# A change to a kernel

A Trainium2 kernel in raw Bass. Each change is traced through the code before it is run; then its result is given, and at the end why.

## The inputs

From the reference program:

~~~python
D_MODEL = 2048
BATCH = 1
SEQ = 256
DEPTH = 1
CHUNK = 64
MIX_WIDTH = D_MODEL
POOL_WIDTH = MIX_WIDTH // 2
POOL_WINDOWS = (2, 4, 8, 16)
POOL_GROUP = POOL_WIDTH // len(POOL_WINDOWS)
HGRN_WIDTH = MIX_WIDTH - POOL_WIDTH
HGRN_HEAD_DIM = 128
HGRN_HEADS = HGRN_WIDTH // HGRN_HEAD_DIM
IN_WIDTH = POOL_WIDTH + 4 * HGRN_WIDTH
D_FF = 4 * D_MODEL
EPS = 1e-6
GRID_W = 64
CTX_LEN = 256
N_MIXERS = 3
N_MOD = 6
NEG_INF = -1e30
D_FF_2 = 5632
FFN_CONV = 3
CHUNK_2 = 128
A_WIDTH = 2 * D_MODEL
A_GROUPS = 16
NA_HEADS = 16
NA_HEAD_DIM = D_MODEL // NA_HEADS
NA_KH_MAX = 8
NA_KW = 16
RNN_WIDTH = D_MODEL
RNN_HEADS = 16
RNN_HEAD_DIM = RNN_WIDTH // RNN_HEADS
RNN_CONV = 4
RG_C = 8.0
N_A_LAYERS = (DEPTH + N_MIXERS - 1) // N_MIXERS
N_B_LAYERS = (DEPTH + N_MIXERS - 2) // N_MIXERS
N_C_LAYERS = (DEPTH + N_MIXERS - 3) // N_MIXERS
_drawn_inputs = setup_inputs
def setup_inputs(seed=0):
    out = dict(first_inputs(seed))
    for name, value in second_inputs(seed + 1).items():
        if name != "x":
            out[name + "_2"] = value
    return out
def setup_inputs(seed=0):
    import zlib
    import numpy as np
    out = dict(_drawn_inputs(seed))
    spreads = {}
    factors = {'pool_b': 4.947,
     'ada_b_2': 2.673,
     'ffn_conv_b_2': 7.666,
     'a_g_v_2': 3.61,
     'a_b_s_2': 2.764}
    for name, (base, spread) in spreads.items():
        noise = np.random.default_rng([zlib.crc32(name.encode()), seed]).standard_normal(out[name].shape)
        drawn = base * np.exp(spread * noise) if base else spread * noise
        out[name] = jnp.asarray(drawn.astype(out[name].dtype))
    for name, factor in factors.items():
        out[name] = (out[name] * factor).astype(out[name].dtype)
    return out
~~~

## The kernel

This version passes the check below. Parts that the changes do not touch are left out, as marked.

~~~python
import concourse.bass as bass
from concourse import mybir
from contextlib import ExitStack
F32 = mybir.dt.float32
F32R = mybir.dt.float32r
I32 = mybir.dt.int32
ACT = mybir.ActivationFunctionType
ALU = mybir.AluOpType
AX = mybir.AxisListType
P = 128
T = 256
D = 2048
KT = D // P
NC = 512
MT = NC // P
UK = 2
UW = UK * NC
RING = 4
# ... lines 19 to 34 left out
G_MLP = 14
G_AV = G_MLP + 32
G_AU = G_AV + 8
G_FF = G_AU + 16
G_FT = G_FF + 24
G_DT = G_FT + 6
GROUPS = G_DT + 4
DTU = 6
UNITS = GU * G_DT + 4 * DTU
VECS = 6
ADA_PER_GROUP = 4
ADA_PER_VEC = 32
H_A, H_F = 16, 24
S_X, S_MIX, S_X1, S_MLP, S_X2, S_ATT, S_END = range(7)
# ... lines 49 to 55 stand in the diff
def units_of(j):
    return DTU if j >= G_DT else GU
def ada_tile(j, i):
    if j in (G_AV - 1, G_AV):
        return None
    if j > G_AV:
        j -= 2
    if not G_MLP <= j < G_MLP + VECS * 8:
# ... lines 64 to 66 left out
def build(nc, xt, wstream, astream, adab, gains, rows, gvrow, cwp, bsp, wsT, poolw, poolp, lbl, masks, corr,
          eye_in, out):
    ctx = ExitStack()
    with ctx:
        ctx.enter_context(nc.sbuf_tensor("slab", [P, SPAN // 4], F32))
# ... lines 72 to 80 left out
        sem = lambda n: ctx.enter_context(nc.semaphore(n))
        KB = 1024
        raw = place("raw", region(16 * KB), [P, RING, UW])
        whi = place("whi", region(16 * KB), [P, RING, UW], F32R)
        wlo = place("wlo", region(16 * KB), [P, RING, UW], F32R)
        xs = place("xs", region(32 * KB), [P, KT, 2 * T], F32R)
# ... lines 87 to 94 left out
        xn = place("xn", o_t, [P, 3, 2, T])
# ... lines 96 to 98 left out
        t1 = place("t1", o_t + 6 * KB, [P, 2, NC])
# ... lines 100 to 141 left out
        mod = place("mod", region(VECS * 64), [P, VECS, KT])
        part = place("part", region(VECS * 128), [P, VECS, 2, KT])
        geff = place("geff", region(64), [P, KT])
        asum = place("asum", region(64), [P, KT])
        eye_back = place("eye_back", region(512), [P, P])
        eye = place("eye", region(512), [P, P])
# ... lines 148 to 155 left out
        msum = place("msum", region(32), [P, 2, 3])
        var = place("var", region(64), [P, 7, 2])
        sd = place("sd", region(64), [P, 7, 2])
        rs = place("rs", region(64), [P, 7, 2])
# ... lines 160 to 167 left out
        bank = [ctx.enter_context(nc.psum_tensor(f"bank{i}", [P, NC], F32)) for i in range(4)]
        mis = [ctx.enter_context(nc.psum_tensor(f"mis{i}", [P, NC], F32)) for i in range(4)]
# ... lines 170 to 184 left out
        lo_ready = sem("lo_ready")
        unit_used = sem("unit_used")
        bank_free = sem("bank_free")
# ... lines 188 to 205 left out
        gx_ready = sem("gx_ready")
        x_new = sem("x_new")
        ss_ready = sem("ss_ready")
        var_ready = sem("var_ready")
# ... lines 210 to 215 stand in the diff
        rsb_made = sem("rsb_made")
        rsb_ready = sem("rsb_ready")
        xs_hi = sem("xs_hi")
        xs_lo = sem("xs_lo")
# ... lines 220 to 225 stand in the diff
        mix_hi = sem("mix_hi")
        mix_lo = sem("mix_lo")
        h_sg = sem("h_sg")
        h_ff = sem("h_ff")
# ... lines 230 to 256 left out
        dve_step = sem("dve_step")
# ... lines 258 to 260 left out
        def same_bank_before(hf, it):
            if it >= 3:
                return item(hf, it - 2)
            return item(0, ITEMS - 3 + it) if hf else None
# ... lines 265 to 271 stand in the diff
            return ap.rearrange("p (a t) -> p a t", a=2)
        def sum_bank(j, b):
            if j < G_FF:
                return bank[2 * (j % 2) + b]
            return (bank, mis)[j % 2][b]
        def evac_at(j):
            if j == G_DT:
                return first_unit(j) + 10
# ... lines 280 to 282 left out
        def _(sp):
            def unit(n):
                if n >= RING:
                    sp.wait_ge(lo_ready, n - RING + 1)
# ... lines 287 to 363 left out
        def _(pe):
            def feature_unit(kt0, n, first, last, pb, second=None, middle=None):
                pe.wait_ge(lo_ready, n + 1)
                slot = n % RING
                for k in range(UK):
                    if middle and k:
                        middle()
                    if second and k:
                        pe.wait_ge(*second)
                    for m in range(MT):
                        o = bank[pb + m // 2][:, (m % 2) * T:(m % 2 + 1) * T]
                        c = slice(k * NC + m * P, k * NC + (m + 1) * P)
                        h, l = xs[:, kt0 + k, 0:T], xs[:, kt0 + k, T:2 * T]
                        st = first and k == 0 and m % 2 == 0
                        sp_ = last and k == UK - 1
                        pe.matmul(o, whi[:, slot, c], h, start=st, stop=False, skip_group_check=True)
# ... lines 380 to 390 stand in the diff
                        pe.matmul(banks[m][:, :], whi[:, slot, c], xs[:, kt0 + k, :], start=first and k == 0, stop=False,
                                  skip_group_check=True)
                    for k in range(UK):
                        c = slice(k * NC + m * P, k * NC + (m + 1) * P)
                        mm = pe.matmul(banks[m][:, 0:T], wlo[:, slot, c], xs[:, kt0 + k, 0:T], start=False,
                                       stop=last and k == UK - 1, skip_group_check=True)
                mm.then_inc(unit_used, 1)
            def token_unit(src, kt0, n, first, last, banks, second=None, middle=None):
                pe.wait_ge(lo_ready, n + 1)
                slot = n % RING
                for k in range(UK):
                    if middle and k:
                        middle()
                    if second and k:
                        pe.wait_ge(*second)
                    c = slice(k * NC, (k + 1) * NC)
                    for b in range(2):
# ... lines 408 to 412 left out
                        mm = pe.matmul(o, h, wlo[:, slot, c], start=False, stop=last and k == UK - 1)
                mm.then_inc(unit_used, 1)
            def token_half(src, kt0, n, last, o, b):
                slot = n % RING
                h = slice(b * P, (b + 1) * P)
                l = slice(T + b * P, T + (b + 1) * P)
                for k in range(UK):
# ... lines 420 to 422 left out
                    mm = pe.matmul(o, src[:, kt0 + k, h], wlo[:, slot, c], start=False, stop=last and k == UK - 1)
                return mm
            def last_unit(src, kt0, n, banks):
                pe.wait_ge(lo_ready, n + 1)
                token_half(src, kt0, n, True, banks[0], 0).then_inc(half_ready, 1)
                token_half(src, kt0, n, True, banks[1], 1).then_inc(unit_used, 1)
            def group(j, src, token=True, wait=None, between=None, by_halves=False, second=None, middle=None):
                n, units = first_unit(j), units_of(j)
                if j >= 2:
                    pe.wait_ge(bank_free, 2 * j if j == G_FF else 2 * j - 2)
                for u in range(units):
                    if wait:
                        pe.wait_ge(*wait(u))
                    if by_halves and u == units - 1:
                        last_unit(src, UK * u, n + u, [sum_bank(j, b)[:, :] for b in range(2)])
# ... lines 438 to 445 stand in the diff
                    if between:
                        between(u)
# ... lines 448 to 462 stand in the diff
                            src = x[:, b, (2 * i + k) * P:(2 * i + k + 1) * P]
# ... lines 464 to 469 stand in the diff
                    if z < 2:
                        return (xs_lo, 8 * z + u + 1) if u else (piece_lo, z + 1)
                    return (xs_lo, 16 + 7 * (z - 2) + u) if u else (tile_lo, 2 * (z - 2) + 1)
# ... lines 473 to 483 stand in the diff
                for m in range(MT):
                    for b in range(2):
                        mm = pe.transpose(mis[pair + m // 2][:, (m % 2) * T + b * P:(m % 2) * T + (b + 1) * P],
                                          t1[:, b, m * P:(m + 1) * P], eye[:, :])
                    if m % 2:
                        mm.then_inc(tr_done, 1)
            def level(hf, it):
                m, b = LEVELS[it - 1], mis[it % 2]
# ... lines 492 to 494 left out
                if m == P:
                    for h in range(4):
                        mm = pe.matmul(b[:, h * P:(h + 1) * P], kk[:, h * T:h * T + P], qe[:, h * T + P:(h + 1) * T],
                                       start=True, stop=True)
                else:
                    pe.wait_ge(h_both, hf * (len(LEVELS) - 1) + it)
                    for h in range(4):
                        k = slice(h * P, (h + 1) * P)
                        mm = pe.matmul(b[:, k].rearrange("p (n m) -> p n m", m=m), kc[:, it % 2, k],
                                       halves(qe[:, h * T:(h + 1) * T], m)[:, :, 1, :], start=True, stop=True)
                mm.then_inc(h_sc, 1)
            def diagonal(hf):
# ... lines 507 to 509 left out
                for s in range(8):
                    h, tt = s // 2, s % 2
                    mm = pe.matmul(mis[2 + tt][:, h * P:(h + 1) * P], kk[:, h * T + tt * P:h * T + (tt + 1) * P],
                                   qq[:, 4 * hf + h, tt * P:(tt + 1) * P], start=True, stop=True)
                mm.then_inc(h_sc, 1)
            def turn():
                pe.wait_ge(h_evac, 2 * ITEMS)
                pe.wait_ge(bank_free, 12)
                for c in range(2):
                    mm = pe.matmul(mis[c][:, :], eye_back[:, :], vv[:, 1, c * NC:(c + 1) * NC], start=True, stop=True)
                mm.then_inc(h_turn, 1)
            def weigh():
                pe.wait_ge(h_turned, 2)
                for hh in range(HEADS):
# ... lines 524 to 528 left out
                    mm = pe.matmul(mis[2 + hf][:, c], sc[:, hf, 1, h, :], v[1], start=False, stop=True)
# ... lines 530 to 540 left out
            def heads_to_features(hf):
                pe.wait_ge(h_y, hf + 1)
                pe.wait_ge(mix_t, 4)
                for hh in range(4 * hf, 4 * hf + 4):
                    for b in range(2):
                        mm = pe.transpose(mis[hh // 2][:, (hh % 2) * T + b * P:(hh % 2) * T + (b + 1) * P],
# ... lines 547 to 549 left out
            def busy(times, operand):
                for _ in range(times):
                    pe.matmul(mis[3][:, 0:P], operand[:, :], operand[:, :], start=True, stop=True)
            def rs_row():
                pe.wait_ge(rsw_ready, 1)
                for b in range(2):
                    mm = pe.matmul(mis[3][:, b * P:(b + 1) * P], rsw[:, b, :], eye[:, :], start=True, stop=True)
# ... lines 557 to 565 left out
            for j in range(G_OUT):
                def between(u, j=j):
                    if (j, u) == (0, 7):
                        rs_row()
                    if (j, u) in work:
                        hf, it = work[(j, u)]
                        level(hf, it) if it else diagonal(hf)
                    if (j, u) == (6, 1):
                        turn()
                    if (j, u) == (6, 3):
                        weigh()
                    if (j, u) == (8, 5):
                        pool()
                    if (j, u) == (9, 6):
                        heads_to_features(0)
                group(j, xs, token=j in (4, 5, 8, 9), wait=normed(0), between=between,
                      second=None if j else (xs_lo, 1), middle=None if j else entering(0))
            for i in range(2 * GU):
                g, u = i // (GU // 2) % 2, i % (GU // 2) + i // GU * (GU // 2)
                if u == 0:
                    pe.wait_ge(bank_free, 2 * (G_OUT + g) - 2)
# ... lines 587 to 590 left out
            for g in (2, 3):
                group(G_OUT + g, hs, by_halves=g == 3)
            pe.wait_ge(mix_lo, 8)
            busy(12, eye)
            enter(1)
            for q in range(4):
# ... lines 597 to 609 stand in the diff
                        if g == 0 and u == 2:
# ... lines 611 to 620 stand in the diff
                    pe.wait_ge(tok_ready, H_A + g)
                for b in range(2):
                    for s in range(2):
                        mm = pe.matmul(mis[b][:, s * T:(s + 1) * T], ws[:, 2 * g + s, :], vs[:, b, s * T:(s + 1) * T],
                                       start=True, stop=True)
                mm.then_inc(mixs_ready, 1)
            for half in range(2):
                for p in range(4):
                    g = 4 * half + p
                    def between(u, p=p, g=g):
                        if u == 2 and p:
                            pe.wait_ge(hid_lo, 2 * (H_A + g - 1))
                            hidden_to_features(H_A + g - 1, 2)
                        if u == 4:
                            if not g:
                                pe.wait_ge(ws_arrived, 16 * 8)
                            spatial(g)
                    group(G_AU + 8 * half + p, xs, wait=normed(2), between=between)
                for g in range(4):
                    def between(u, g=g):
                        if g == 0 and u == 2:
                            pe.wait_ge(hid_lo, 2 * (H_A + 4 * half + 3))
# ... lines 643 to 649 stand in the diff
                for p in range(ups):
                    group(G_FF + 12 * c + p, xs, token=False, wait=normed(3),
                          between=entering(3) if c == 0 and p == 0 else None,
                          second=None if c or p else (tile_lo, 4))
                if c < 2:
                    for g in range(4):
                        group(G_FF + 12 * c + ups + g, hs, wait=lambda u: (hid_lo, 2 * (H_F + 4 * c) + u + 1))
            hid = lambda u: (hid_lo, 2 * (H_F + 8) + u + 1)
            for i in range(2 * DTU):
                g, u = (i // 4 % 2, i % 4) if i < 8 else ((i - 8) // 2, 4 + i % 2)
                j = G_DT + g
                if u == 0:
                    pe.wait_ge(bank_free, 2 * j - 2)
                pe.wait_ge(*hid(u))
                token_unit(hs, UK * u, first_unit(G_DT) + i, u == 0, u == DTU - 1, [sum_bank(j, b) for b in range(2)])
            group(G_DT + 2, hs, wait=hid)
            j = G_DT + 3
            pe.wait_ge(bank_free, 2 * j - 2)
            for u in range(2):
                token_unit(hs, UK * u, first_unit(j) + u, u == 0, False, [sum_bank(j, b) for b in range(2)])
            for u in range(2, DTU):
                pe.wait_ge(lo_ready, first_unit(j) + u + 1)
                mm = token_half(hs, UK * u, first_unit(j) + u, u == DTU - 1, sum_bank(j, 0)[:, :], 0)
# ... lines 673 to 676 left out
        def _(act):
            steps, cells, squares = [0], [0], [0]
            def link(ins):
                ins.then_inc(act_step, 1)
                steps[0] += 1
                act.wait_ge(act_step, steps[0])
# ... lines 683 to 690 left out
            def split(n):
                if n >= UNITS:
                    return
                slot = n % RING
                act.wait_ge(raw_arrived[slot], 16 * (n // RING + 1))
                if n >= RING:
                    act.wait_ge(unit_used, n - RING + 1)
                act.activation(whi[:, slot, :], raw[:, slot, :], ACT.Copy).then_inc(hi_ready, 1)
            def body(j, evac, after=None, done=0, last=True):
                units = units_of(j)
# ... lines 701 to 708 left out
                act.activation(cell(), one[:, :], ACT.Sqrt)
            def sums_read(s):
                act.activation(cell(), one[:, :], ACT.Copy).then_inc(ss_ready, 1)
            def root(s):
                act.wait_ge(var_ready, s + 1)
                act.activation(sd[:, s, :], var[:, s, :], ACT.Sqrt, bias=eps[:, :], scale=1.0 / D
                               ).then_inc(sd_ready, 1)
            def feature_tmp(z, i):
                act.wait_ge(xt_done, 8 * z + i + 1)
                if i == 2:
                    act.wait_ge(tile_lo, 2 * (z - 2) + 2)
                elif i > 2:
                    act.wait_ge(xs_lo, 16 + 7 * (z - 2) + i - 2)
                for k in range(2):
                    t = 2 * i + k
                    ins = act.activation(t1[:, i % 2, k * T:(k + 1) * T], mis[i % 4][:, k * T:(k + 1) * T], ACT.Identity,
                                         scale=geff[:, t:t + 1], bias=mod[:, 2 * (z - 2), t:t + 1])
                ins.then_inc(tm_ready, 1)
            def scaled_features(z, j, after):
                for i in range(8):
                    act.wait_ge(xt_done, 8 * z + i + 1)
                    for k in range(2):
                        t = 2 * i + k
                        ins = act.activation(xs[:, t, 0:T], mis[bank_of(z, i, k)][:, k * T:(k + 1) * T], ACT.Copy,
                                             scale=gain[:, z, t:t + 1])
                        if (i, k) == (0, 0):
                            ins.then_inc(piece_hi, 1)
                    ins.then_inc(xs_hi, 1)
# ... lines 737 to 765 stand in the diff
                    act.activation(hs[:, tile + 2 * m:tile + 2 * m + 2, 0:T], tiles(mis[pair + m][:, :]), ACT.Copy
                                   ).then_inc(hid_hi, 1)
            def prep(hf):
                act.wait_ge(bank_free, 4 * hf + 4)
# ... lines 770 to 799 left out
            def mix_heads(i):
                act.wait_ge(h_tr, i + 1)
                for k in range(2):
                    hh = 2 * i + k
                    ins = act.activation(hs[:, 8 + hh, 0:T], mis[i][:, k * T:(k + 1) * T], ACT.Copy,
                                         scale=pp[:, 2, hh:hh + 1])
# ... lines 806 to 1061 left out
        def _(dve):
            steps = [0]
            def link(ins):
                ins.then_inc(dve_step, 1)
                steps[0] += 1
                dve.wait_ge(dve_step, steps[0])
            def split(n):
                if n >= UNITS:
                    return
                slot = n % RING
                dve.wait_ge(hi_ready, n + 1)
                dve.tensor_tensor(wlo[:, slot, :], raw[:, slot, :], whi[:, slot, :].bitcast(F32), ALU.subtract
                                  ).then_inc(lo_ready, 1)
# ... lines 1075 to 1081 left out
            def body(j, evac, after=None, done=0, keep_back=0, before=None):
                units = units_of(j)
# ... lines 1084 to 1094 left out
            def ada_take(v, behind):
                dve.wait_ge(ada_used, (v + 1) * ADA_PER_VEC)
                dve.wait_ge(lo_ready, behind + 1)
                link(dve.tensor_tensor(asum[:, :], part[:, v, 0, :], part[:, v, 1, :], ALU.add))
                dve.tensor_tensor(mod[:, v, :], asum[:, :], ab[:, v, :], ALU.add).then_inc(mod_ready, 1)
            def variance(s, w, parts=None):
                dve.wait_ge(ss_ready, s + 1)
                dve.tensor_reduce(var[:, s, :], ssq[:, s, :, 0:w] if parts is None else parts, AX.X, ALU.add
                                  ).then_inc(var_ready, 1)
            def inverse(s):
                dve.wait_ge(sd_ready, s + 1)
                dve.reciprocal(rs[:, s, :], sd[:, s, :]).then_inc(rs_ready, 1)
                dve.wait_ge(rs_ready, s + 1)
# ... lines 1108 to 1113 stand in the diff
                ins.then_inc(xn_ready, 1)
            def normed_sum(s, c, w):
                for b in range(2):
                    o = x[:, b, c:c + w]
                    ins = dve.scalar_tensor_tensor(out=o, in0=acc[:, b, c:c + w], scalar=rs[:, s, b:b + 1], in1=o,
                                                   op0=ALU.mult, op1=ALU.add)
# ... lines 1120 to 1128 stand in the diff
                                  xs[:, 2 * i:2 * i + 2, 0:T].bitcast(F32), ALU.subtract).then_inc(xs_lo, 1)
            def scaled_lo(z, i):
                for k in range(2):
                    t = 2 * i + k
                    if (i, k) == (0, 0):
                        dve.wait_ge(piece_hi, z + 1)
                    else:
                        dve.wait_ge(xs_hi, 8 * z + i + 1)
                    ins = dve.scalar_tensor_tensor(out=xs[:, t, T:2 * T], in0=mis[bank_of(z, i, k)][:, k * T:(k + 1) * T],
                                                   scalar=gain[:, z, t:t + 1], in1=xs[:, t, 0:T].bitcast(F32),
                                                   op0=ALU.mult, op1=ALU.subtract)
# ... lines 1140 to 1160 stand in the diff
                    c = slice(tile + 2 * m, tile + 2 * m + 2)
                    dve.tensor_tensor(hs[:, c, T:2 * T], tiles(mis[pair + m][:, :]), hs[:, c, 0:T].bitcast(F32),
                                      ALU.subtract).then_inc(hid_lo, 1)
            def prep(hf):
                dve.wait_ge(h_sg, hf + 1)
# ... lines 1166 to 1219 left out
            def pooled(part):
# ... lines 1221 to 1234 left out
                for g, w in enumerate(WINDOWS):
                    s = (sa, sb_)[g % 2]
                    o = uu[:, 2 * g:2 * g + 2, PAD:]
                    ins = dve.scalar_tensor_tensor(out=o, in0=s[:, 2 * g:2 * g + 2, PAD:], scalar=1.0 / w, in1=o,
# ... lines 1239 to 1263 left out
            def norm_heads(hf):
# ... lines 1265 to 1267 left out
                for b in range(2):
                    o = oo[:, b, hf * NC:(hf + 1) * NC].rearrange("p (h e) -> p h e", e=HD)
                    ins = dve.tensor_tensor(o, o, hv[:, b, h4].rearrange("p (h o) -> p h o", o=1).to_broadcast([P, 4, HD]),
                                            ALU.mult)
                ins.then_inc(h_y, 1)
            def heads_lo(i):
                dve.wait_ge(mix_hi, 5 + i)
                for k in range(2):
                    hh = 2 * i + k
                    ins = dve.scalar_tensor_tensor(out=hs[:, 8 + hh, T:2 * T], in0=mis[i][:, k * T:(k + 1) * T],
# ... lines 1278 to 1280 left out
            def bounds():
# ... lines 1282 to 1285 left out
                dve.tensor_tensor(lb2[:, 1, :], lb2[:, 1, :], lbm[:, :], ALU.subtract).then_inc(lb_s, 1)
                dve.wait_ge(lb_s, 2)
                link(dve.tensor_tensor(lbm[:, :], lb2[:, 0, :], lb2[:, 1, :], ALU.add))
                link(dve.reciprocal(lbm[:, :], lbm[:, :]))
                link(dve.tensor_tensor(lbt[:, :], lb2[:, 0, :], lbm[:, :], ALU.mult))
                link(dve.tensor_scalar(oml[:, :], lbt[:, :], -1.0, 1.0, ALU.mult, ALU.add))
            dve.memset(ones[:, :], 1.0)
            dve.memset(eps[:, :], EPS)
            dve.memset(one[:, :], 1.0).then_inc(cst, 1)
# ... lines 1295 to 1301 stand in the diff
            def scaled_out(j):
                dve.wait_ge(rsb_ready, 1)
                dve.wait_ge(bank_free, 2 * j)
                dve.wait_ge(unit_used, evac_at(j))
                f = rsb[:, :].rearrange("p (o t) -> p o t", o=1).to_broadcast([P, 2, T])
                for b in range(2):
                    dve.tensor_tensor(dsts[j](b), tiles(bank[2 * (j % 2) + b][:, :]), f, ALU.mult).then_inc(bank_free, 1)
# ... lines 1309 to 1356 left out
            def take_mix(g):
                j = G_OUT + g
                for b in range(2):
# ... lines 1360 to 1362 left out
                    dve.tensor_tensor(acc[:, b, g * NC:(g + 1) * NC], bank[2 * (j % 2) + b][:, :],
                                      gmix[:, g * NC:(g + 1) * NC], ALU.mult).then_inc(bank_free, 1)
# ... lines 1365 to 1382 left out
            inverse(S_MIX)
            dve.wait_ge(bank_free, 2 * G_MLP)
            def joined(i):
                if i < 2:
# ... lines 1387 to 1393 stand in the diff
                    o = acc[:, b, g * NC:(g + 1) * NC]
                    if q:
                        ins = dve.tensor_tensor(o, bank[2 * (j % 2) + b][:, :], o, ALU.add)
                    else:
                        ins = dve.tensor_copy(o, bank[2 * (j % 2) + b][:, :])
                    ins.then_inc(bank_free, 1)
            def take_mlp(j, g):
                k = slice(g * NC, (g + 1) * NC)
                if g < 3:
                    dve.wait_ge(unit_used, evac_at(j))
                for b in range(2):
                    if g == 3 and b == 0:
                        dve.wait_ge(half_ready, 2)
                    elif g == 3:
                        dve.wait_ge(unit_used, evac_at(j))
# ... lines 1409 to 1412 left out
                for b in range(2):
                    dve.wait_ge(y_ready, 2 * g + b + 1)
                    dve.tensor_tensor(acc[:, b, k], t1[:, b, :], gmlp[:, k], ALU.mult).then_inc(z_ready, 1)
# ... lines 1416 to 1422 left out
            for q in range(4):
                for p in range(4):
                    j, hg = G_MLP + 8 * q + p, 4 * q + p
# ... lines 1426 to 1433 left out
                for g in range(4):
                    j = G_MLP + 8 * q + 4 + g
                    def after(i, j=j, q=q, g=g):
                        if i == 3 and g == 0:
                            hidden_lo(4 * q + 3, 12, 2)
                        if g == 3 and i == 4:
# ... lines 1440 to 1443 left out
                            if q == 3:
                                dve.scalar_tensor_tensor(out=geff[:, :], in0=mod[:, 1, :], scalar=1.0, in1=gain[:, 2, :],
                                                         op0=ALU.add, op1=ALU.mult)
                    body(j, (lambda: take_mlp(j, g)) if q == 3 else (lambda: add_up(j, q, g)), after=after,
                         keep_back=2 if q == 3 and g == 3 else 0)
            inverse(S_MLP)
# ... lines 1450 to 1471 stand in the diff
            dve.wait_ge(ssv_ready, 1)
            dve.tensor_reduce(rv[:, :], ssv[:, :, :], AX.X, ALU.add).then_inc(var_v, 1)
            dve.wait_ge(sd_v, 1)
            link(dve.reciprocal(rv[:, :], rv[:, :]))
            def scaled_v(g):
# ... lines 1477 to 1479 left out
                for b in range(2):
                    ins = dve.scalar_tensor_tensor(out=vs[:, b, :], in0=vtok[:, b, g * NC:(g + 1) * NC],
                                                   scalar=rv[:, b:b + 1], in1=gvb[:, :], op0=ALU.mult, op1=ALU.mult)
                ins.then_inc(vs_ready, 1)
            def spatial_gate(j, g):
                dve.wait_ge(mixs_ready, g + 1)
                dve.wait_ge(tr_done, 2 * (H_A + g))
                for b in range(2):
                    dve.wait_ge(bank_free, 2 * j + b + 1)
                    for s in range(2):
                        c = slice(s * T, (s + 1) * T)
                        ins = dve.scalar_tensor_tensor(out=t1[:, b, c], in0=mis[b][:, c],
# ... lines 1492 to 1505 left out
            def gated(j, g, gate, squared):
# ... lines 1507 to 1510 left out
                for b in range(2):
                    o = x[:, b, g * NC:(g + 1) * NC]
                    dve.wait_ge(bank_free, 2 * j + b + 1)
                    ins = dve.tensor_tensor(o, o, t0[:, b, :], ALU.add)
# ... lines 1515 to 1533 left out
                        dve.wait_ge(gate_arrived[0], 16)
                    body(j, (lambda: gated_last(j, g, gate2)) if half and g == 3 else (lambda: gated(j, g, gate2, half)),
                         after=after, keep_back=2 if half and g == 3 else 0)
            dve.scalar_tensor_tensor(out=geff[:, :], in0=mod[:, 3, :], scalar=1.0, in1=gain[:, 3, :],
                                     op0=ALU.add, op1=ALU.mult)
# ... lines 1539 to 1545 stand in the diff
                    dve.wait_ge(zl_ready, (2 * pair + (1 if off else 0)) * MT + m + 1)
                    ins = dve.tensor_tensor(z, (bank, mis)[j % 2][m][:, 0:T], z, ALU.add)
                    if m % 2:
                        ins.then_inc(bank_free, 1)
            def taps(b, j, pair, off):
                dve.wait_ge(zt_ready, pair * 4 + (b + 1 + (2 if off else 0)))
                for tap in (0, 2):
                    for m in range(2):
# ... lines 1554 to 1556 left out
                        ins = dve.scalar_tensor_tensor(out=o, in0=zs[:, j % 2, 2 * b + m, s:s + T - 1],
# ... lines 1558 to 1635 left out
    def units(w, cols, rows=None):
# ... lines 1637 to 1712 left out
~~~

## The check

Each version is built for the chip and then run in the instruction-level simulator with its race detector on. The run must end, and the outputs must be finite and agree with the reference within bounds. A version can fail by a data race, a semaphore race, a deadlock, NaN or inf, wrong values, a read of memory that it has not written, or a refusal by the build. The simulator fills memory that was never written with NaN and refuses most reads of bytes that still belong to an earlier tile.

## Change 1, to the kernel above

~~~diff
--- before.py
+++ after.py
@@ -49,7 +49,7 @@
 SQ_MIX, SQ_MLP = 4, 16
 OUT_ACT = 768
 X_PARTS = ((0, T), (T, 2 * T), (2 * T, 4 * T), (4 * T, 6 * T), (6 * T, 8 * T))
-AHEAD = (2, 3, 2, 3)
+AHEAD = 2
 ROW_MIX, ROW_MLP, ROW_END, ROW_C = range(4)
 def first_unit(j):
     return j * GU if j <= G_DT else G_DT * GU + (j - G_DT) * DTU
@@ -210,6 +210,8 @@
         sd_ready = sem("sd_ready")
         rs_ready = sem("rs_ready")
         xn_ready = sem("xn_ready")
+        xn_first = sem("xn_first")
+        xt_first = sem("xt_first")
         xt_done = sem("xt_done")
         tm_ready = sem("tm_ready")
         rsw_ready = sem("rsw_ready")
@@ -219,7 +221,6 @@
         xs_lo = sem("xs_lo")
         piece_hi = sem("piece_hi")
         piece_lo = sem("piece_lo")
-        tile_t = sem("tile_t")
         tile_hi = sem("tile_hi")
         tile_lo = sem("tile_lo")
         mix_t = sem("mix_t")
@@ -265,7 +266,7 @@
         def span_at(l):
             return 4 * T - 2 * (4 * T // LEVELS[l])
         def bank_of(z, i, k):
-            return 3 if z < 2 and (i, k) == (0, 1) else i % 4
+            return 3 if (i, k) == (0, 1) else i % 4
         def halves(ap, m):
             return ap.rearrange("p (n s m) -> p n s m", s=2, m=m)
         def tiles(ap):
@@ -380,11 +381,22 @@
                         pe.matmul(o, whi[:, slot, c], l, start=False, stop=False, skip_group_check=True)
                         mm = pe.matmul(o, wlo[:, slot, c], h, start=False, stop=sp_, skip_group_check=True)
                 mm.then_inc(unit_used, 1)
-            def wide_unit(kt0, n, first, last, banks, second=None):
+            def opening_unit(kt0, n, banks, second):
                 pe.wait_ge(lo_ready, n + 1)
                 slot = n % RING
-                if second:
-                    pe.wait_ge(*second)
+                for k in range(UK):
+                    if k:
+                        pe.wait_ge(*second)
+                    for m in range(MT):
+                        c = slice(k * NC + m * P, k * NC + (m + 1) * P)
+                        pe.matmul(banks[m][:, :], whi[:, slot, c], xs[:, kt0 + k, :], start=k == 0, stop=False,
+                                  skip_group_check=True)
+                        mm = pe.matmul(banks[m][:, 0:T], wlo[:, slot, c], xs[:, kt0 + k, 0:T], start=False, stop=False,
+                                       skip_group_check=True)
+                mm.then_inc(unit_used, 1)
+            def wide_unit(kt0, n, first, last, banks):
+                pe.wait_ge(lo_ready, n + 1)
+                slot = n % RING
                 for m in range(MT):
                     for k in range(UK):
                         c = slice(k * NC + m * P, k * NC + (m + 1) * P)
@@ -438,8 +450,10 @@
                     elif token:
                         token_unit(src, UK * u, n + u, u == 0, u == units - 1, [sum_bank(j, b) for b in range(2)],
                                    None if u else second, (lambda u=u: middle(u)) if middle else None)
+                    elif j >= G_FF and second and u == 0:
+                        opening_unit(UK * u, n + u, (bank, mis)[j % 2], second)
                     elif j >= G_FF:
-                        wide_unit(UK * u, n + u, u == 0, u == units - 1, (bank, mis)[j % 2], None if u else second)
+                        wide_unit(UK * u, n + u, u == 0, u == units - 1, (bank, mis)[j % 2])
                     else:
                         feature_unit(UK * u, n + u, u == 0, u == units - 1, 2 * (j % 2),
                                      None if u else second, (lambda u=u: middle(u)) if middle else None)
@@ -448,15 +462,21 @@
             def to_features(z, i):
                 if z == 0:
                     pe.wait_ge(x_arrived[i if i < 2 else i // 2 + 1], 16)
+                elif (z, i) == (3, 0):
+                    pe.wait_ge(xn_first, 1)
                 else:
                     pe.wait_ge(xn_ready, 8 * (z - 1) + i + 1)
                 if i == 3 and z < 2:
                     pe.wait_ge(xs_lo, 8 * z + 1)
+                elif i == 3:
+                    pe.wait_ge(tile_lo, 2 * (z - 2) + 2)
                 if i >= 4 and z < 2:
                     pe.wait_ge(xs_lo, 8 * z + i - 3)
-                elif i >= 4:
-                    pe.wait_ge(tm_ready, 7 * (z - 2) + i - 4) if i > 4 else pe.wait_ge(tile_t, 2 * (z - 2) + 2)
+                elif i > 4:
+                    pe.wait_ge(tm_ready, 7 * (z - 2) + i - 4)
                 for k in range(2):
+                    if (z, i, k) == (3, 0, 1):
+                        pe.wait_ge(xn_ready, 8 * (z - 1) + 1)
                     for b in range(2):
                         o = mis[bank_of(z, i, k)][:, k * T + b * P:k * T + (b + 1) * P]
                         if z < 2:
@@ -464,6 +484,8 @@
                         else:
                             src = xn[:, i % 3, b, k * P:(k + 1) * P]
                         mm = pe.transpose(o, src, eye[:, :])
+                    if z >= 2 and (i, k) == (0, 0):
+                        mm.then_inc(xt_first, 1)
                 mm.then_inc(xt_done, 1)
             def normed(z):
                 def wait(u):
@@ -473,11 +495,16 @@
                 return wait
             def entering(z):
                 def between(u):
-                    if u + AHEAD[z] < 8:
-                        to_features(z, u + AHEAD[z])
+                    if u + AHEAD < 8:
+                        to_features(z, u + AHEAD)
                 return between
+            def after_first(z):
+                def middle(u):
+                    if 0 < u < 8 - AHEAD:
+                        to_features(z, u + AHEAD)
+                return middle
             def enter(z):
-                for i in range(AHEAD[z]):
+                for i in range(AHEAD):
                     to_features(z, i)
             def hidden_to_features(hg, pair):
                 pe.wait_ge(tok_ready, hg + 1)
@@ -597,13 +624,14 @@
                 for p in range(4):
                     j, hg = G_MLP + 8 * q + p, 4 * q + p
                     def between(u, q=q, p=p, hg=hg):
-                        if q == 0 and p == 0:
-                            entering(1)(u)
+                        if (q, p, u) == (0, 0, 0):
+                            to_features(1, AHEAD)
                         if u == 2 and p:
                             if hg >= 3:
                                 pe.wait_ge(hid_lo, 2 * (hg - 2))
                             hidden_to_features(hg - 1, 2 * ((hg - 1) % 2))
-                    group(j, xs, wait=normed(1), between=between, second=None if hg else (xs_lo, 9))
+                    group(j, xs, wait=normed(1), between=between, second=None if hg else (xs_lo, 9),
+                          middle=None if hg else after_first(1))
                 for g in range(4):
                     j = G_MLP + 8 * q + 4 + g
                     def between(u, q=q, g=g):
@@ -611,10 +639,14 @@
                             pe.wait_ge(hid_lo, 2 * (4 * q + 2))
                             hidden_to_features(4 * q + 3, 2)
                     group(j, hs, wait=lambda u: (hid_lo, 8 * q + u + 1), between=between, by_halves=q == 3 and g == 3)
-            busy(27, eye)
+            busy(25, eye)
             enter(2)
             for g in range(8):
-                group(G_AV + g, xs, wait=normed(2), second=None if g else (tile_lo, 2), middle=None if g else entering(2))
+                def between(u, g=g):
+                    if (g, u) == (0, 0):
+                        to_features(2, AHEAD)
+                group(G_AV + g, xs, wait=normed(2), between=between, second=None if g else (tile_lo, 2),
+                      middle=None if g else after_first(2))
             def spatial(g):
                 pe.wait_ge(vs_ready, g + 1)
                 if g:
@@ -643,7 +675,7 @@
                             hidden_to_features(H_A + 4 * half + 3, 2)
                     group(G_AU + 8 * half + 4 + g, hs, wait=lambda u: (hid_lo, 2 * (H_A + 4 * half) + u + 1),
                           between=between, by_halves=half == 1 and g == 3)
-            busy(16, eye)
+            busy(15, eye)
             enter(3)
             for c in range(3):
                 ups = 8 if c < 2 else 6
@@ -737,29 +769,20 @@
                     after(i)
                     if 2 <= i < 2 + RING:
                         split(first_unit(j) + RING + i - 2)
-            def features(z, j, first=None):
-                act.wait_ge(xt_done, 8 * z + 1)
+            def features(z, j):
                 for k in range(2):
-                    o = t1[:, 0, k * T:(k + 1) * T]
-                    act.activation(o, mis[0][:, k * T:(k + 1) * T], ACT.Identity, scale=geff[:, k:k + 1],
-                                   bias=mod[:, 2 * (z - 2), k:k + 1]).then_inc(tile_t, 1)
-                    act.wait_ge(tile_t, 2 * (z - 2) + k + 1)
-                    act.activation(xs[:, k, 0:T], o, ACT.Copy).then_inc(tile_hi, 1)
-                late = 1 if z == 2 else 0
-                for i in range(8):
-                    if z == 2 and i:
-                        feature_tmp(z, i)
-                    elif 0 < i < 7:
-                        feature_tmp(z, i + 1)
-                    if i:
-                        act.wait_ge(tm_ready, 7 * (z - 2) + i)
-                        act.activation(xs[:, 2 * i:2 * i + 2, 0:T], tiles(t1[:, i % 2, :]), ACT.Copy).then_inc(xs_hi, 1)
-                    if i == 0 and z == 3:
-                        feature_tmp(z, 1)
-                    if first:
-                        first(i)
-                    if 2 + late <= i < 2 + late + RING:
-                        split(first_unit(j) + RING + i - 2 - late)
+                    if k == 0:
+                        act.wait_ge(xt_first, z - 1)
+                    else:
+                        act.wait_ge(xt_done, 8 * z + 1)
+                    act.activation(xs[:, k, 0:T], mis[bank_of(z, 0, k)][:, k * T:(k + 1) * T], ACT.Identity,
+                                   scale=geff[:, k:k + 1], bias=mod[:, 2 * (z - 2), k:k + 1]).then_inc(tile_hi, 1)
+                for i in range(1, 8):
+                    feature_tmp(z, i)
+                    act.wait_ge(tm_ready, 7 * (z - 2) + i)
+                    act.activation(xs[:, 2 * i:2 * i + 2, 0:T], tiles(t1[:, i % 2, :]), ACT.Copy).then_inc(xs_hi, 1)
+                    if 3 <= i < 3 + RING:
+                        split(first_unit(j) + RING + i - 3)
             def hidden_hi(hg, tile, pair):
                 for m in range(2):
                     act.wait_ge(tr_done, 2 * hg + m + 1)
@@ -1108,6 +1131,15 @@
             def normalised(z, s, i):
                 if i >= 3:
                     dve.wait_ge(xt_done, 8 * z + i - 2)
+                if (z, i) == (3, 0):
+                    for k in range(2):
+                        c = slice(k * P, (k + 1) * P)
+                        for b in range(2):
+                            ins = dve.tensor_scalar(xn[:, 0, b, c], x[:, b, c], rs[:, s, b:b + 1], None, ALU.mult)
+                        if k == 0:
+                            ins.then_inc(xn_first, 1)
+                    ins.then_inc(xn_ready, 1)
+                    return
                 for b in range(2):
                     ins = dve.tensor_scalar(xn[:, i % 3, b, :], x[:, b, i * T:(i + 1) * T], rs[:, s, b:b + 1], None,
                                             ALU.mult)
@@ -1120,9 +1152,15 @@
                 return ins
             def first_lo(z):
                 for k in range(2):
+                    o = t1[:, 0, k * T:(k + 1) * T]
+                    if k == 0:
+                        dve.wait_ge(xt_first, z - 1)
+                    else:
+                        dve.wait_ge(xt_done, 8 * z + 1)
+                    link(dve.tensor_scalar(o, mis[bank_of(z, 0, k)][:, k * T:(k + 1) * T], geff[:, k:k + 1],
+                                           mod[:, 2 * (z - 2), k:k + 1], ALU.mult, ALU.add))
                     dve.wait_ge(tile_hi, 2 * (z - 2) + k + 1)
-                    dve.tensor_tensor(xs[:, k, T:2 * T], t1[:, 0, k * T:(k + 1) * T], xs[:, k, 0:T].bitcast(F32),
-                                      ALU.subtract).then_inc(tile_lo, 1)
+                    dve.tensor_tensor(xs[:, k, T:2 * T], o, xs[:, k, 0:T].bitcast(F32), ALU.subtract).then_inc(tile_lo, 1)
             def features_lo(z, i):
                 dve.wait_ge(xs_hi, 16 + 7 * (z - 2) + i)
                 dve.tensor_tensor(xs[:, 2 * i:2 * i + 2, T:2 * T], tiles(t1[:, i % 2, :]),
@@ -1140,21 +1178,27 @@
                     if (i, k) == (0, 0):
                         ins.then_inc(piece_lo, 1)
                 ins.then_inc(xs_lo, 1)
-            def features(z, piece, j, first=None, then=None, lead=3, late=0, kept=0):
-                for i in range(lead):
+            def scaled_features(z, piece, j, then):
+                for i in range(AHEAD):
                     piece(i)
                 for i in range(8):
-                    if first:
-                        first(i)
-                    first_lo(z) if z >= 2 and i == 0 else (scaled_lo if z < 2 else features_lo)(z, i)
-                    if then:
-                        then(i)
-                    if i + lead < 8:
-                        piece(i + lead)
-                    if i < kept:
-                        split(first_unit(j) + RING + i - kept)
-                    if 2 + late <= i < 2 + late + RING:
-                        split(first_unit(j) + RING + i - 2 - late)
+                    scaled_lo(z, i)
+                    then(i)
+                    if i + AHEAD < 8:
+                        piece(i + AHEAD)
+                    if 2 <= i < 2 + RING:
+                        split(first_unit(j) + RING + i - 2)
+            def features(z, piece, j):
+                for i in range(AHEAD):
+                    piece(i)
+                first_lo(z)
+                piece(AHEAD)
+                for i in range(1, 8):
+                    features_lo(z, i)
+                    if i + AHEAD < 8:
+                        piece(i + AHEAD)
+                    if i < 3 + RING:
+                        split(first_unit(j) + 1 + i)
             def hidden_lo(hg, tile, pair):
                 for m in range(2):
                     dve.wait_ge(hid_hi, 2 * hg + m + 1)
@@ -1295,7 +1339,7 @@
             link(dve.memset(sc[:, :, :, :, :], 0.0))
             split(0)
             dve.wait_ge(gain_arrived, 16)
-            features(0, lambda i: None, 0, then=lambda i: split(1 + i) if i < 3 else None)
+            scaled_features(0, lambda i: None, 0, lambda i: split(1 + i) if i < 3 else None)
             dsts = {0: lambda b: fg[:, 2 * b:2 * b + 2, :], 1: lambda b: qq[:, 2 * b:2 * b + 2, :],
                     2: lambda b: fg[:, 4 + 2 * b:6 + 2 * b, :], 3: lambda b: qq[:, 4 + 2 * b:6 + 2 * b, :],
                     6: lambda b: uu[:, 2 * b:2 * b + 2, PAD:], 7: lambda b: uu[:, 4 + 2 * b:6 + 2 * b, PAD:]}
@@ -1387,7 +1431,7 @@
                     normed_sum(S_MIX, i * T, T).then_inc(xn_ready, 1)
                 elif i % 2 == 0:
                     normed_sum(S_MIX, i * T, NC).then_inc(xn_ready, 2)
-            features(1, joined, G_MLP, first=lambda i: split(first_unit(G_MLP) + RING - 1) if i == 0 else None)
+            scaled_features(1, joined, G_MLP, lambda i: split(first_unit(G_MLP) + RING - 1) if i == 1 else None)
             def add_up(j, q, g):
                 dve.wait_ge(unit_used, evac_at(j))
                 for b in range(2):
@@ -1450,22 +1494,25 @@
             dve.wait_ge(ss_ready, S_X2 + 1)
             dve.wait_ge(bank_free, 2 * G_AV)
             link(dve.tensor_reduce(msum[:, :, :], sum3[:, :, :, :], AX.X, ALU.add))
-            v = var[:, S_X2, :].rearrange("p (b o) -> p b o", o=1)
-            r = rs[:, S_MLP, :].rearrange("p (b o) -> p b o", o=1)
-            link(dve.tensor_tensor(v, msum[:, :, 1:2], r, ALU.mult))
-            link(dve.tensor_tensor(v, v, msum[:, :, 2:3], ALU.add))
-            link(dve.tensor_tensor(v, v, r, ALU.mult))
-            dve.tensor_tensor(var[:, S_X2, :], var[:, S_X2, :], var[:, S_X1, :], ALU.add).then_inc(var_ready, 1)
+            for b in range(2):
+                ins = dve.scalar_tensor_tensor(out=var[:, S_X2, b:b + 1], in0=msum[:, b, 1:2], scalar=rs[:, S_MLP, b:b + 1],
+                                               in1=msum[:, b, 2:3], op0=ALU.mult, op1=ALU.add)
+            link(ins)
+            for b in range(2):
+                v = var[:, S_X2, b:b + 1]
+                ins = dve.scalar_tensor_tensor(out=v, in0=v, scalar=rs[:, S_MLP, b:b + 1], in1=var[:, S_X1, b:b + 1],
+                                               op0=ALU.mult, op1=ALU.add)
+            ins.then_inc(var_ready, 1)
             def joined_normalised(i):
                 if i == 0:
                     link(normed_sum(S_MLP, 0, T))
                     inverse(S_X2)
-                elif i == 1:
-                    link(normed_sum(S_MLP, T, T))
-                elif i % 2 == 0:
+                elif i < 6:
+                    link(normed_sum(S_MLP, i * T, T))
+                elif i == 6:
                     link(normed_sum(S_MLP, i * T, NC))
                 normalised(2, S_X2, i)
-            features(2, joined_normalised, G_AV, lead=2, late=1, kept=2)
+            features(2, joined_normalised, G_AV)
             for g in range(8):
                 body(G_AV + g, None, done=RING if g == 0 else 0,
                      after=lambda i: ada_take(3, first_unit(G_AV + 1) + RING + i) if (g, i) == (1, 7) else None)
@@ -1539,7 +1586,7 @@
             variance(S_ATT, 4)
             inverse(S_ATT)
             dve.wait_ge(gx_ready, 8)
-            features(3, lambda i: normalised(3, S_ATT, i), G_FF, kept=2)
+            features(3, lambda i: normalised(3, S_ATT, i), G_FF)
             def sums_of_parts(j, pair, off):
                 for m in range(MT):
                     z = zs[:, j % 2, m, :]
~~~

### Trace

1. The hunks in order.
- `AHEAD` goes from (2,3,2,3) to 2.
- New semaphores `xn_first`, `xt_first`; `tile_t` removed.
- `bank_of(z,0,1)` is 3 for every z.
- New `opening_unit` on `banks[m]`; `wide_unit` loses `second`; `group` dispatches to it.
- `to_features` gains waits on `xn_first`, `tile_lo`, `xn_ready` and an `xt_first` increment.
- New `after_first`; stages z=1 and z=2 use it; `busy` counts drop.
- ACT `features` writes `xs[:, k, 0:T]` straight from `mis`, loses `first`, and is reordered.
- DVE `normalised(3,·,0)` is split; `first_lo` reads `mis` into `t1`.
- DVE `features` becomes two functions with a new split order.
- `var[:, S_X2]` comes from `scalar_tensor_tensor`; `joined_normalised` uses other widths.

2. Who reads the first transposed tile at z=2? PE `to_features(2,0)` writes `mis[0][:, 0:256]` for k=0 and increments `xt_first` to 1. For k=1 it writes `mis[3][:, 256:512]` and takes `xt_done` to 17.
- ACT: `act.wait_ge(xt_first, z - 1)`, then reads `mis[bank_of(z, 0, k)][:, k * T:(k + 1) * T]`, which is `mis[0][:, 0:256]`.
- DVE `first_lo`: `dve.wait_ge(xt_first, z - 1)`, then `tensor_scalar` from the same `mis[0][:, 0:256]`.

Both reads are released by the same value 1. PE writes k=1 into bank 3, so TensorE is out of bank 0 by then.

3. Does anything order ACT's read against DVE's read? In `first_lo` the line `dve.wait_ge(tile_hi, 2 * (z - 2) + k + 1)` stands after the PSUM read and guards only the subtract. ACT waits on nothing from DVE between `xt_first` and its activation. Earlier waits do not help. DVE passes `piece(0)` and `piece(1)` and ACT passes whatever precedes `features`, but `xt_first` follows `piece(0)`, and neither read increments anything the other waits on first. The pair repeats for k=1 on `mis[3]` behind `xt_done >= 17`, and at z=3 behind `xt_first >= 2` and `xt_done >= 25`.

The Trainium skill, "PSUM — Partial Sum Buffer", states that two different engines on one bank and quadrant collide, a ScalarE read with a VectorE read included. The run then ends with an error and readers get wrong data. All 128 partitions are read by both engines. Before the change only ACT read this bank and DVE took `t1`. `scaled_lo` reads PSUM only after `piece_hi` or `xs_hi`. This is a new unordered bank conflict.

4. Is bank 3 free when `to_features(z,3)` overwrites it? The new wait is `tile_lo >= 2*(z-2)+2`, which is 2 and then 4. That increment follows DVE's linked PSUM read and `tile_hi`, which follows ACT's read, so both readers are done. For i=4 (bank 0) no wait remains at z≥2, but PE has already passed the i=3 wait in program order, and that value covers k=0 too. For i=5, `tm_ready >= 7*(z-2)+1` marks `feature_tmp(z,1)` done with `mis[1]`; i=7 needs 3, the read of `mis[3]`. Closed.

5. `t1[:, 0]` now has a DVE writer. ACT's next write there is `feature_tmp(z,2)`, behind `act.wait_ge(tile_lo, 2 * (z - 2) + 2)`. The earlier readers of `t1` at z=2 include the multiplies in `take_mlp`, on DVE with links in between, and ACT's squares in `y_squares`, which DVE waits for through `ss_ready`. At z=3 the earlier readers are PE transposes whose results DVE consumed through `hid_hi`. `xn` and `t1` share a region: `xn` is 3×2×256×4 = 6144 bytes and `t1` starts at `o_t + 6 * KB`, so they do not overlap.

6. Does `geff` reach its new reader? DVE writes it without an increment. At z=3 `variance` and `inverse` with its `rs_ready` wait follow before `first_lo`. At z=2 several links follow. ACT reads it behind `xt_first`, which descends from later DVE work. The scalars `geff` and `mod` are both fp32 pointers and only one tensor input is in PSUM, so the operands are legal.

7. Deadlock at z=2? DVE runs p0, p1, `first_lo`, p2, split(+1), which follows `features_lo(1)`, then p3, and so on. PE runs enter(0,1), unit 0, then `to_features(2,2)`.
- Unit 0 needs `lo_ready` for unit +0. The loop's splits are +2..+7 (`1 + i`, i=1..6), which corrects the label above. The old code made +2,+3 and +4..+7, so the set is the same and +0,+1 were split earlier.
- At u=1 `middle` calls `to_features(2,3)`, needing p3, which DVE issues after `features_lo(1)` and before split(+2).
- p3 waits `xt_done >= 17`, long met. p7 is issued at i=5, waits `xt_done >= 21`, and is needed at u=5.
- ACT split(+4) at i=3 needs `unit_used` for unit +0. DVE split(+4) follows `features_lo(3)`, and PE needs it at u=4. Split(+7) needs unit +3 used.

No cycle forms.

8. Deadlock at z=3? Group `G_FF` = 70 is even, so sums go to `bank` and transposes to `mis`. `opening_unit` k=0 is behind `tile_lo >= 3` and k=1 behind `tile_lo >= 4`. `between(u)` transposes u+2, needing p(u+2), which is issued after `features_lo(u)`, which PE awaited before unit u. `xn_ready` still rises by 8 per stage: 8 after z=1, 16 after z=2, and 17 is met by the last of the four split writes. `normalised(3,·,3)` waits `xt_done >= 25` before reusing `xn[:, 0]`. The chain is live.

9. Accumulation in `opening_unit`: `start=k == 0` on a whole-bank write per m, and every later matmul adds. The sum equals that of `wide_unit`.

10. At z=1, `AHEAD` is now 2. `joined` gives `xn_ready` 1, 2, 4, 6, 8 at i=0, 1, 2, 4, 6. `to_features(1,3)` needs 4 and `xs_lo >= 9`. Split(+3) moves to after `scaled_lo(1,1)`, still ahead of split(+4) at i=2, so the `lo_ready` order holds. The z=0 call is equivalent to the old one.

11. The variance is (msum1·r + msum2)·r + var_X1 as before, with `link(ins)` between the two pairs. `joined_normalised` covers columns 0..1536 in six pieces of 256, then 1536..2048 at i=6, each linked before `normalised`.

12. The ACT call sites of `features` are left out; the printed signature has lost `first`, and the diff alters no call there.

13. Weighing: counts, bank reuse and values close. The one open fault is steps 2–3. ACT and DVE read `mis[0]`, then `mis[3]`, with no ordering on any schedule, first at z=2. Some doubt remains whether a read-against-read pair is reported by the detector, on which the Trainium skill does not say. The forecast is a PSUM bank conflict reported as a data race in `first_lo(2)` against ACT `features(2)`.

Verdict before the run: it fails with a data race (chance of passing: 30 in 100).

### Result

The version failed with a data race.

~~~text
PsumBankConflict: PSUM bank conflict (core 0): DVE READ(mis0) and the earlier Activation READ(mis0) both use PSUM bank 4, partitions 0-31, and nothing orders them: the earlier instruction is Activation instruction #613 and engine DVE is only synchronized with Activation instructions through #611.
Prior Instruction I-17445 : ACT Activation wait:S[xt_first]>=1 out=[dt.float32r@xs_52_set:[[8192, 128], [1, 256]]] in=[dt.float32@mis0_set:[[512, 128], [1, 256]], dt.float32@mod_101_set:[[96, 128], [1, 1]], dt.float32@geff_103_set:[[16, 128], [1, 1]], 0] func=ActivationFunctionType.Identity  update:S[tile_hi]++1
Current Instruction I-21054 : DVE TensorScalarPtr wait:S[xt_first]>=1 out=[dt.float32@t1_59_set:[[1024, 128], [1, 256]]] in=[dt.float32@mis0_set:[[512, 128], [1, 256]], dt.float32@geff_103_set:[[16, 128], [1, 1]], dt.float32@mod_101_set:[[96, 128], [1, 1]]] op0=AluOpType.mult reverse0=False op1=AluOpType.add reverse1=False apply_transpose=False is_tensor_scalar_addr=False is_scalar_tensor_tensor=False is_tensor_tensor_scan=False negate_second_output=False  update:S[dve_step]++1
~~~

## Why change 1 failed

Another version passed the same check. Against the failing version (the hunks that bear on the fault; 2 others are left out):

~~~diff
--- before.py
+++ after.py
@@ -211,7 +211,6 @@
         rs_ready = sem("rs_ready")
         xn_ready = sem("xn_ready")
         xn_first = sem("xn_first")
-        xt_first = sem("xt_first")
         xt_done = sem("xt_done")
         tm_ready = sem("tm_ready")
         rsw_ready = sem("rsw_ready")
@@ -221,6 +220,8 @@
         xs_lo = sem("xs_lo")
         piece_hi = sem("piece_hi")
         piece_lo = sem("piece_lo")
+        tile_t = sem("tile_t")
+        tile_again = sem("tile_again")
         tile_hi = sem("tile_hi")
         tile_lo = sem("tile_lo")
         mix_t = sem("mix_t")
@@ -267,6 +268,8 @@
             return 4 * T - 2 * (4 * T // LEVELS[l])
         def bank_of(z, i, k):
             return 3 if (i, k) == (0, 1) else i % 4
+        def again(k):
+            return mis[2] if k else bank[2]
         def halves(ap, m):
             return ap.rearrange("p (n s m) -> p n s m", s=2, m=m)
         def tiles(ap):
@@ -484,9 +487,15 @@
                         else:
                             src = xn[:, i % 3, b, k * P:(k + 1) * P]
                         mm = pe.transpose(o, src, eye[:, :])
-                    if z >= 2 and (i, k) == (0, 0):
-                        mm.then_inc(xt_first, 1)
-                mm.then_inc(xt_done, 1)
+                    if z >= 2 and i == 0:
+                        mm.then_inc(tile_t, 1)
+                        if k == 0:
+                            pe.wait_ge(bank_free, 2 * (G_AV, G_FF)[z - 2])
+                        for b in range(2):
+                            mm = pe.transpose(again(k)[:, b * P:(b + 1) * P], xn[:, 0, b, k * P:(k + 1) * P], eye[:, :])
+                        mm.then_inc(tile_again, 1)
+                if z < 2 or i:
+                    mm.then_inc(xt_done, 1)
             def normed(z):
                 def wait(u):
                     if z < 2:
@@ -771,10 +780,7 @@
                         split(first_unit(j) + RING + i - 2)
             def features(z, j):
                 for k in range(2):
-                    if k == 0:
-                        act.wait_ge(xt_first, z - 1)
-                    else:
-                        act.wait_ge(xt_done, 8 * z + 1)
+                    act.wait_ge(tile_t, 2 * (z - 2) + k + 1)
                     act.activation(xs[:, k, 0:T], mis[bank_of(z, 0, k)][:, k * T:(k + 1) * T], ACT.Identity,
                                    scale=geff[:, k:k + 1], bias=mod[:, 2 * (z - 2), k:k + 1]).then_inc(tile_hi, 1)
                 for i in range(1, 8):
@@ -1153,11 +1161,8 @@
             def first_lo(z):
                 for k in range(2):
                     o = t1[:, 0, k * T:(k + 1) * T]
-                    if k == 0:
-                        dve.wait_ge(xt_first, z - 1)
-                    else:
-                        dve.wait_ge(xt_done, 8 * z + 1)
-                    link(dve.tensor_scalar(o, mis[bank_of(z, 0, k)][:, k * T:(k + 1) * T], geff[:, k:k + 1],
+                    dve.wait_ge(tile_again, 2 * (z - 2) + k + 1)
+                    link(dve.tensor_scalar(o, again(k)[:, 0:T], geff[:, k:k + 1],
                                            mod[:, 2 * (z - 2), k:k + 1], ALU.mult, ALU.add))
                     dve.wait_ge(tile_hi, 2 * (z - 2) + k + 1)
                     dve.tensor_tensor(xs[:, k, T:2 * T], o, xs[:, k, 0:T].bitcast(F32), ALU.subtract).then_inc(tile_lo, 1)
~~~

The change gave `mis[bank_of(z, 0, k)]` two readers behind one signal. At z=2 PE's transposes of k=0 raise `xt_first` to 1. That value releases ACT's activation in `features` (I-17445) and DVE's `tensor_scalar` in `first_lo` (I-21054), both reading `mis0`, columns 0:256. DVE's `dve.wait_ge(tile_hi, 2 * (z - 2) + k + 1)` stands after its PSUM read, so nothing orders the two. Before the change ACT alone read the bank and DVE read `t1`.

The rule is in the Trainium skill, "PSUM — Partial Sum Buffer": two engines on one bank and quadrant collide, read against read included. The message agrees. A chip would be harmed when the reads overlap: the page reports an error status and wrong data for colliding readers (not run here).

The repair cures it. PE transposes the tile a second time into `again(k)`, which is `bank[2]` or `mis[2]`, and raises `tile_again`. DVE reads that copy, while ACT keeps `mis[0]` and `mis[3]` behind `tile_t`. No bank has two readers at once. The write into `bank[2]` waits for `bank_free`. At z=3 the `start` matmul of group `G_FF` into `bank[2]` waits for `tile_lo`, which follows DVE's read; at z=2 group `G_AV` sums into `bank[0]` and `bank[1]`, so it does not touch that copy.

The trace in hindsight. The forecast was right. Step 3 decided it: both reads wait only on `xt_first >= 1`, and `tile_hi` follows DVE's read. The result settles step 13's doubt: the detector reports read against read.

Step 7's opening list is wrong in two ways. "split(+1), which follows `features_lo(1)`" should be +2 (`1 + i`, i=1), as the step itself corrected. The list also puts that split ahead of p3, while the code issues `piece(i + AHEAD)` before the split, as the step says further down. Neither slip bears on the verdict. Step 5 leaned on lines left out of the listing, and step 12 on ACT call sites that are left out. No second fault was named.

To carry over. When a change lets a second engine read a PSUM tile directly, check that a semaphore orders its read against the first engine's read, or that each has its own bank. A shared wait on the producer orders neither reader against the other.
